# Reordering of weight loads and low-part splits around the first projection group in the front phase

A Trainium2 kernel in raw Bass, reviewed for correctness before it was run.

## The reference

~~~python
import jax, jax.numpy as jnp
from jax import lax
import numpy as np
D_MODEL = 1024
BATCH = 1
SEQ = 2048
DEPTH = 1
DEC_BATCH = 1
DEC_SEQ = 32
PAST_LEN = 1024
CHUNK = 64
D_MIX = D_MODEL
ML_HEADS = 4
ML_DIM = 128
ML_WIDTH = ML_HEADS * ML_DIM
SB_HEADS = 8
SB_DIM = 64
SB_WIDTH = SB_HEADS * SB_DIM
Q_BLOCK = 128
D_FF = 2816
CONV_W = 3
EPS = 1e-6
SPLIT_SIZES = (ML_WIDTH, ML_WIDTH, ML_WIDTH, ML_WIDTH, ML_HEADS, ML_HEADS, SB_WIDTH, SB_WIDTH, SB_WIDTH)
D_IN = 4 * ML_WIDTH + 2 * ML_HEADS + 3 * SB_WIDTH
kernel_name = "hymba_mlstm_stickbreaking_convffn_step"
def rmsnorm(x, w):
    xf = x.astype(jnp.float32)
    y = xf * lax.rsqrt(jnp.mean(xf * xf, axis=-1, keepdims=True) + EPS)
    return (y * w.astype(jnp.float32)).astype(x.dtype)
def adaln(c, w_ada, b_ada):
    mod = jax.nn.silu(c) @ w_ada + b_ada
    return jnp.split(mod[:, None, :], 6, axis=-1)
def split_proj(proj):
    idx, acc = [], 0
    for s in SPLIT_SIZES[:-1]:
        acc += s
        idx.append(acc)
    return jnp.split(proj, idx, axis=-1)
def mlstm_chunk(state, inp):
    C, n, m = state
    q, k, v, ig, lf = inp
    L = q.shape[2]
    b = jnp.cumsum(lf, axis=-1)
    causal = jnp.tril(jnp.ones((L, L), dtype=bool))
    d_log = jnp.where(causal, b[..., :, None] - b[..., None, :] + ig[..., None, :], -jnp.inf)
    inter = b + m[..., None]
    m_t = jnp.maximum(inter, jnp.max(d_log, axis=-1))
    w_intra = jnp.exp(d_log - m_t[..., None])
    w_inter = jnp.exp(inter - m_t)
    s = jnp.einsum('bhtd,bhsd->bhts', q, k) * w_intra
    num = w_inter[..., None] * jnp.einsum('bhtd,bhde->bhte', q, C) + jnp.einsum('bhts,bhse->bhte', s, v)
    den = w_inter * jnp.einsum('bhtd,bhd->bht', q, n) + jnp.sum(s, axis=-1)
    h = num / jnp.maximum(jnp.abs(den), jnp.exp(-m_t))[..., None]
    b_last = b[..., -1]
    w_k = b_last[..., None] - b + ig
    m_new = jnp.maximum(b_last + m, jnp.max(w_k, axis=-1))
    decay = jnp.exp(b_last + m - m_new)
    wk = jnp.exp(w_k - m_new[..., None])
    C_new = decay[..., None, None] * C + jnp.einsum('bhs,bhsd,bhse->bhde', wk, k, v)
    n_new = decay[..., None] * n + jnp.einsum('bhs,bhsd->bhd', wk, k)
    return (C_new, n_new, m_new), h
def mlstm_prompt(q, k, v, ig, lf):
    B, H, T, _ = q.shape
    nc = T // CHUNK
    def to_chunks(t):
        return jnp.moveaxis(t.reshape(t.shape[:2] + (nc, CHUNK) + t.shape[3:]), 2, 0)
    init = (jnp.zeros((B, H, ML_DIM, ML_DIM), jnp.float32),
            jnp.zeros((B, H, ML_DIM), jnp.float32),
            jnp.zeros((B, H), jnp.float32))
    state, h = lax.scan(mlstm_chunk, init, (to_chunks(q), to_chunks(k), to_chunks(v), to_chunks(ig), to_chunks(lf)))
    h = jnp.moveaxis(h, 0, 2).reshape(B, H, T, ML_DIM)
    return h, state
def stick_breaking_block(q, k, v, q_pos, k_pos):
    z = jnp.einsum('bhtd,bhsd->bhts', q, k).astype(jnp.float32) * (SB_DIM ** -0.5)
    mask = k_pos[None, :] < q_pos[:, None]
    log_beta = jnp.where(mask, jax.nn.log_sigmoid(z), -jnp.inf)
    log_1m = jnp.where(mask, jax.nn.log_sigmoid(-z), 0.0)
    rest = lax.cumsum(log_1m, axis=3, reverse=True) - log_1m
    a = jnp.exp(log_beta + rest)
    return jnp.einsum('bhts,bhsd->bhtd', a.astype(v.dtype), v)
def sb_prompt(q, k, v):
    B, H, T, d = q.shape
    nb = T // Q_BLOCK
    qb = jnp.moveaxis(q.reshape(B, H, nb, Q_BLOCK, d), 2, 0)
    k_pos = jnp.arange(T)
    def one_block(args):
        q_blk, start = args
        return stick_breaking_block(q_blk, k, v, start + jnp.arange(Q_BLOCK), k_pos)
    o = lax.map(one_block, (qb, jnp.arange(nb) * Q_BLOCK))
    return jnp.moveaxis(o, 0, 2).reshape(B, H, T, d)
def conv_ffn(h, conv_state, w_up, w_conv, b_conv, w_down):
    u = h @ w_up
    T = u.shape[1]
    padded = jnp.concatenate([conv_state.astype(u.dtype), u], axis=1)
    uc = sum(padded[:, j:j + T] * w_conv[j] for j in range(CONV_W)) + b_conv
    a, g = jnp.split(uc, 2, axis=-1)
    out = (jax.nn.silu(a) * g) @ w_down
    return out, padded[:, -(CONV_W - 1):]
def trunk_layer(x, c, p, ml_state=None, k_past=None, v_past=None, conv_state=None):
    B, T, _ = x.shape
    sh1, sc1, g1, sh2, sc2, g2 = adaln(c, p['w_ada'], p['b_ada'])
    h = rmsnorm(x, p['norm1_w']) * (1 + sc1) + sh1
    mq, mk, mv, mo, mi, mf, sq, sk, sv = split_proj(h @ p['w_in'])
    def heads(t, nh):
        return t.reshape(B, T, nh, -1).transpose(0, 2, 1, 3).astype(jnp.float32)
    q_a = heads(mq, ML_HEADS)
    k_a = heads(mk, ML_HEADS) * (ML_DIM ** -0.5)
    v_a = heads(mv, ML_HEADS)
    ig = (mi + p['b_ig']).astype(jnp.float32).transpose(0, 2, 1)
    lf = jax.nn.log_sigmoid((mf + p['b_fg']).astype(jnp.float32)).transpose(0, 2, 1)
    if ml_state is None:
        h_cell, ml_new = mlstm_prompt(q_a, k_a, v_a, ig, lf)
    else:
        st = tuple(s.astype(jnp.float32) for s in ml_state)
        ml_new, h_cell = mlstm_chunk(st, (q_a, k_a, v_a, ig, lf))
    h_cell = rmsnorm(h_cell.transpose(0, 2, 1, 3), p['ml_norm_w']).reshape(B, T, ML_WIDTH).astype(x.dtype)
    y_a = h_cell * jax.nn.sigmoid(mo)
    q_b = rmsnorm(sq.reshape(B, T, SB_HEADS, SB_DIM), p['sb_q_norm_w'])
    k_rows = rmsnorm(sk.reshape(B, T, SB_HEADS, SB_DIM), p['sb_k_norm_w'])
    v_rows = sv.reshape(B, T, SB_HEADS, SB_DIM)
    if k_past is None:
        o_b = sb_prompt(q_b.transpose(0, 2, 1, 3), k_rows.transpose(0, 2, 1, 3), v_rows.transpose(0, 2, 1, 3))
    else:
        P = k_past.shape[1]
        k_all = jnp.concatenate([k_past.astype(k_rows.dtype), k_rows], axis=1).transpose(0, 2, 1, 3)
        v_all = jnp.concatenate([v_past.astype(v_rows.dtype), v_rows], axis=1).transpose(0, 2, 1, 3)
        o_b = stick_breaking_block(q_b.transpose(0, 2, 1, 3), k_all, v_all, P + jnp.arange(T), jnp.arange(P + T))
    y_b = rmsnorm(o_b.transpose(0, 2, 1, 3).reshape(B, T, SB_WIDTH), p['sb_out_norm_w'])
    mix = jnp.concatenate([y_a, y_b], axis=-1) @ p['w_out']
    x = x + g1 * mix
    h2 = rmsnorm(x, p['norm2_w']) * (1 + sc2) + sh2
    if conv_state is None:
        conv_state = jnp.zeros((B, CONV_W - 1, 2 * D_FF), x.dtype)
    f_out, conv_new = conv_ffn(h2, conv_state, p['w_up'], p['w_conv'], p['b_conv'], p['w_down'])
    x = x + g2 * f_out
    return x, ml_new, k_rows, v_rows, conv_new
def setup_inputs(seed: int = 0) -> dict:
    key = jax.random.key(seed)
    ks = jax.random.split(key, 32)
    nrm = lambda k, shape: jax.random.normal(k, shape, jnp.float32)
    return {
        "x_prompt": nrm(ks[0], (BATCH, SEQ, D_MODEL)),
        "x_sample": nrm(ks[1], (DEC_BATCH, DEC_SEQ, D_MODEL)),
        "c_prompt": nrm(ks[2], (BATCH, D_MODEL)),
        "c_sample": nrm(ks[3], (DEC_BATCH, D_MODEL)),
        "state_mlstm_c": 0.1 * nrm(ks[4], (DEPTH, DEC_BATCH, ML_HEADS, ML_DIM, ML_DIM)),
        "state_mlstm_n": 0.5 * nrm(ks[5], (DEPTH, DEC_BATCH, ML_HEADS, ML_DIM)),
        "state_mlstm_m": 0.5 * nrm(ks[6], (DEPTH, DEC_BATCH, ML_HEADS)),
        "cache_sb_k": nrm(ks[7], (DEPTH, DEC_BATCH, PAST_LEN, SB_HEADS, SB_DIM)),
        "cache_sb_v": nrm(ks[8], (DEPTH, DEC_BATCH, PAST_LEN, SB_HEADS, SB_DIM)),
        "state_ffn_conv": nrm(ks[9], (DEPTH, DEC_BATCH, CONV_W - 1, 2 * D_FF)),
        "w_ada": 0.5 * D_MODEL ** -0.5 * nrm(ks[10], (DEPTH, D_MODEL, 6 * D_MODEL)),
        "b_ada": 0.01 * nrm(ks[11], (DEPTH, 6 * D_MODEL)),
        "norm1_w": 1.0 + 0.02 * nrm(ks[12], (DEPTH, D_MODEL)),
        "w_in": D_MODEL ** -0.5 * nrm(ks[13], (DEPTH, D_MODEL, D_IN)),
        "b_ig": 0.1 * nrm(ks[14], (DEPTH, ML_HEADS)),
        "b_fg": 3.0 + 0.5 * nrm(ks[15], (DEPTH, ML_HEADS)),
        "ml_norm_w": 1.0 + 0.02 * nrm(ks[16], (DEPTH, ML_HEADS, ML_DIM)),
        "sb_q_norm_w": 1.0 + 0.02 * nrm(ks[17], (DEPTH, SB_DIM)),
        "sb_k_norm_w": 1.0 + 0.02 * nrm(ks[18], (DEPTH, SB_DIM)),
        "sb_out_norm_w": 1.0 + 0.02 * nrm(ks[19], (DEPTH, SB_WIDTH)),
        "w_out": D_MIX ** -0.5 * nrm(ks[20], (DEPTH, D_MIX, D_MODEL)),
        "norm2_w": 1.0 + 0.02 * nrm(ks[21], (DEPTH, D_MODEL)),
        "w_up": D_MODEL ** -0.5 * nrm(ks[22], (DEPTH, D_MODEL, 2 * D_FF)),
        "w_conv": CONV_W ** -0.5 * nrm(ks[23], (DEPTH, CONV_W, 2 * D_FF)),
        "b_conv": 0.01 * nrm(ks[24], (DEPTH, 2 * D_FF)),
        "w_down": D_FF ** -0.5 * nrm(ks[25], (DEPTH, D_FF, D_MODEL)),
    }
def reference(x_prompt, x_sample, c_prompt, c_sample, state_mlstm_c, state_mlstm_n, state_mlstm_m,
              cache_sb_k, cache_sb_v, state_ffn_conv, w_ada, b_ada, norm1_w, w_in, b_ig, b_fg,
              ml_norm_w, sb_q_norm_w, sb_k_norm_w, sb_out_norm_w, w_out, norm2_w, w_up, w_conv,
              b_conv, w_down):
    weights = {"w_ada": w_ada, "b_ada": b_ada, "norm1_w": norm1_w, "w_in": w_in, "b_ig": b_ig,
               "b_fg": b_fg, "ml_norm_w": ml_norm_w, "sb_q_norm_w": sb_q_norm_w,
               "sb_k_norm_w": sb_k_norm_w, "sb_out_norm_w": sb_out_norm_w, "w_out": w_out,
               "norm2_w": norm2_w, "w_up": w_up, "w_conv": w_conv, "b_conv": b_conv, "w_down": w_down}
    y_p, y_s = x_prompt, x_sample
    pc, pn, pm, pk, pv, pf = [], [], [], [], [], []
    sc, sn, sm, sk, sv, sf = [], [], [], [], [], []
    for l in range(DEPTH):
        p = {name: w[l] for name, w in weights.items()}
        y_p, (c_new, n_new, m_new), k_new, v_new, f_new = trunk_layer(y_p, c_prompt, p)
        pc.append(c_new); pn.append(n_new); pm.append(m_new); pk.append(k_new); pv.append(v_new); pf.append(f_new)
        y_s, (c_new, n_new, m_new), k_new, v_new, f_new = trunk_layer(
            y_s, c_sample, p, (state_mlstm_c[l], state_mlstm_n[l], state_mlstm_m[l]),
            cache_sb_k[l], cache_sb_v[l], state_ffn_conv[l])
        sc.append(c_new); sn.append(n_new); sm.append(m_new); sk.append(k_new); sv.append(v_new); sf.append(f_new)
    return (y_p, y_s,
            jnp.stack(pc), jnp.stack(pn), jnp.stack(pm), jnp.stack(pk), jnp.stack(pv), jnp.stack(pf),
            jnp.stack(sc), jnp.stack(sn), jnp.stack(sm), jnp.stack(sk), jnp.stack(sv), jnp.stack(sf))
_drawn_inputs = setup_inputs
def setup_inputs(seed=0):
    import zlib
    import numpy as np
    out = dict(_drawn_inputs(seed))
    spreads = {}
    factors = {'cache_sb_k': 4.362,
     'b_fg': 2.693,
     'ml_norm_w': 8.0,
     'sb_q_norm_w': 8.0,
     'sb_k_norm_w': 2.823,
     'sb_out_norm_w': 8.0,
     'norm2_w': 2.784,
     'b_conv': 8.0}
    for name, (base, spread) in spreads.items():
        noise = np.random.default_rng([zlib.crc32(name.encode()), seed]).standard_normal(out[name].shape)
        drawn = base * np.exp(spread * noise) if base else spread * noise
        out[name] = __import__('jax').numpy.asarray(drawn.astype(out[name].dtype))
    for name, factor in factors.items():
        out[name] = (out[name] * factor).astype(out[name].dtype)
    return out
~~~

## The kernel before

This version deadlocked:

~~~text
DeadlockException: Deadlock detected!
simulate(): machine quiescent with 52 timeline(s) still parked — deadlock:
  core 0 I-133: parked on SemWait { wait: SyncWait { sync_type: semaphore, id: 132, ant_name: Some("psum_taken_33"), wait_mode: sem_ge_imm, wait_value: Some(16), wait_reg: None }, receive_overhead_ns: 0 }
  core 0 I-1586: parked on SemWait { wait: SyncWait { sync_type: semaphore, id: 151, ant_name: Some("gates_summed_52"), wait_mode: sem_ge_imm, wait_value: Some(1), wait_reg: None }, receive_overhead_ns: 7 }
  core 0 I-1588: parked on DeviceAcquire { device: Engine { engine: DVE, component: WAIT_STAGE }, role: OTHER, parts: DeviceParts { mask: 65535, mode: 0 } }
  core 0 I-1590: parked on DeviceAcquire { device: Engine { engine: DVE, component: WAIT_STAGE }, role: OTHER, parts: DeviceParts { mask: 65535, mode: 0 } }
  core 0 I-1592: parked on DeviceAcquire { device: Engine { engine: DVE, component: WAIT_STAGE }, role: OTHER, parts: DeviceParts { mask: 65535, mode: 0 } }
  core 0 I-2170: parked on SemWait { wait: SyncWait { sync_type: semaphore, id: 128, ant_name: Some("w_high_29"), wait_mode: sem_ge_imm, wait_value: Some(9), wait_reg: None }, receive_overhead_ns: 35 }
  core 0 I-2172: parked on DeviceAcquire { device: Engine { engine: Pool, component: WAIT_STAGE }, role: OTHER, parts: DeviceParts { mask: 65535, mode: 0 } }
[cut]
~~~

Parts that the change does not touch are left out, as marked.

~~~python
from contextlib import ExitStack
import numpy as np
import concourse.bass as bass
from concourse import mybir
F32 = mybir.dt.float32
F32R = mybir.dt.float32r
ACT = mybir.ActivationFunctionType
ALU = mybir.AluOpType
AX = mybir.AxisListType
P = 128
D = 1024
KD = D // P
SEQ, DEC, PAST = 2048, 32, 1024
NPT = SEQ // P
NT = NPT + 1
TOK = NT * P
MH, MD = 4, 128
SH, SD = 8, 64
W5 = 512
FF = 2816
NF = FF // P
EPS = 1e-6
FAR = -1e30
NPB = PAST // P
NMOD = 2 * KD
# ... lines 26 to 37 left out
class Kernel:
# ... lines 39 to 41 left out
    def sem(self, name):
        self.nsem += 1
        self.own.append(self.nc.alloc_semaphore(f"{name}_{self.nsem}"))
# ... lines 45 to 51 left out
    def scratch(self, name, shape, dt=F32):
        self.d[name] = self.nc.dram_tensor(name, shape, dt, kind="Internal").ap()
        return self.d[name]
def sbuf(nc, ctx, name, shape, dt=F32):
    return ctx.enter_context(nc.sbuf_tensor(name, shape, dt))
def psum(nc, ctx, name, shape):
    return ctx.enter_context(nc.psum_tensor(name, shape, F32))
# ... lines 59 to 73 left out
def front(k, c, gc, dec):
    nc, d = k.nc, k.d
    NG, NN = 7, 2
    FIRST = (NG - NN) * NT
    NQ = NG * KD
    NR, NW, NS, NB, NX = 2, 12, 3, 4, 3
    AHEAD = NW - KD
    BY_ACT = 4
    HN = MH * NT
    last = NT - 1
    spans = [(n * W5, W5) for n in range(SEQ // W5)] + [(SEQ, P)]
    small_in, zero, sig_ready, silu_ready, mod_summed, rows_ready, mod_turned, mod_ready, lead, scale1 = k.sems(
        "small_loaded", "constants_set", "sigmoid_ready", "silu_ready", "mod_summed", "mod_rows_ready", "mod_turned",
        "mod_ready", "scale_plus_one", "scale_ready")
    ada_in = [k.sem(f"w_ada_loaded{n}") for n in range(4)]
    x_in = [k.sem(f"x_loaded{n}") for n in range(NX)]
    squared, std1_ready, rstd1_ready, x_scaled, x_turned, act_part, dve_part, h_high, h_low = k.sems(
        "x_squared", "x_std", "x_rstd", "x_scaled", "x_turned", "h_act_part", "h_dve_part", "h_high", "h_low")
    raw_in = [k.sem(f"w_raw_loaded{n}") for n in range(NR)]
    w_high, w_low, w_used, summed, taken = k.sems("w_high", "w_low", "w_used", "projected", "psum_taken")
    stored = [k.sem(f"proj_stored{n}") for n in range(NS)]
    squares, reduced, std_ready, rstd_ready, scaled, weighted, q_scaled, turned, turn_taken = k.sems(
        "squares", "reduced", "std_ready", "rstd_ready", "scaled", "weighted", "q_weight_scaled", "qk_turned", "turn_taken")
    turn_low, low_stored = k.sems("turn_low", "low_stored")
    turn_stored = [k.sem("turn_stored0"), k.sem("turn_stored1")]
    wg_high, wg_low, gates_summed, gates_taken, gates_stored = k.sems(
        "wg_high", "wg_low", "gates_summed", "gates_taken", "gates_stored")
    (rows_set, rows_in, biased, abs_ready, e_ready, l_ready, lf_ready, run_ready, ends_turned, ends_taken, joined, cut, ends_ready,
     before_ready, before_turned, before_taken, m_ready, u_ready, dl_ready, w_ready, diag_ready, w_turned, dec_summed, cols_taken,
     rows_stored, init_ready, m_kept, norms_in) = k.sems(
        "rows_set", "rows_loaded", "gates_biased", "abs_ready", "exp_ready", "ln_ready", "log_forget_ready", "running_ready",
        "ends_turned", "ends_taken", "ends_joined", "ends_cut", "ends_ready", "before_ready", "before_turned", "before_taken",
        "m_ready", "u_ready", "decay_ready", "weights_ready", "diagonal_ready", "weights_turned", "decay_summed", "columns_taken",
        "rows_stored", "initial_ready", "last_kept", "norm_weights_loaded")
    with ExitStack() as s:
        with ExitStack() as early:
            h_plain = [sbuf(nc, early, f"h1_plain{n}", [P, KD, TOK]) for n in range(2)]
            xs = sbuf(nc, early, "px", [P, NX + 1, D])
        hH = sbuf(nc, s, "h1H", [P, KD, TOK], F32R)
        hL = sbuf(nc, s, "h1L", [P, KD, TOK], F32R)
        late = sbuf(nc, s, "plate", [P, NW - KD, 2, W5], F32R)
        ring = sbuf(nc, s, "pring", [P, KD, 2, W5], F32R)
        raw = sbuf(nc, s, "praw", [P, NR, W5])
        stage = sbuf(nc, s, "pstage", [P, NS, W5])
        turnbuf = sbuf(nc, s, "pturn", [P, 3, W5], F32R)
        nst = sbuf(nc, s, "pnst", [P, 2, 3, SH])
        nw = sbuf(nc, s, "pnw", [P, 2, SD])
        st = sbuf(nc, s, "pst", [P, NX, 3])
        cT = sbuf(nc, s, "pcT", [P, KD, 2])
        sg = sbuf(nc, s, "psg", [P, KD, 2])
        n1 = sbuf(nc, s, "pn1", [P, KD])
        wg = sbuf(nc, s, "pwg", [P, KD, 8])
        wgH = sbuf(nc, s, "pwgH", [P, KD, 8], F32R)
        wgL = sbuf(nc, s, "pwgL", [P, KD, 8], F32R)
        gb = sbuf(nc, s, "pgb", [HN, 2])
        gcol = sbuf(nc, s, "pgcol", [HN, 2])
        ones = sbuf(nc, s, "pones", [HN, P])
        dd = sbuf(nc, s, "pdd", [HN, HN])
        ends = sbuf(nc, s, "pends", [1, 2, MH, NT])
        m0 = sbuf(nc, s, "pm0", [1, MH])
        m_end = sbuf(nc, s, "pm_end", [1, 2, MH])
        pad = sbuf(nc, s, "ppad", [8, P - DEC])
        acc = psum(nc, s, "pacc", [P, NB, W5])
        R = psum(nc, s, "pR", [P, 4, W5])
        block = s.enter_context(nc.Block())
        ada = h_plain[1][:, :, 0:4 * W5]
        bias, rows = h_plain[0][0:2, 0, 0:4 * W5], h_plain[0][0:2, 1, 0:4 * W5]
        x = lambda t: xs[:, t % NX]
        junk = xs[:, NX]
        xT = lambda t: R[:, 2 * (t % 2):2 * (t % 2) + 2].rearrange("p b n -> p (b n)")
        which = lambda t: slice(int(t == NPT), int(t == NPT) + 1)
        h_raw = lambda t: h_plain[1][:, :, tok(t)]
        qH = lambda m: turnbuf[:, m % 2].rearrange("p (j e) -> p j e", e=P)
        qL = turnbuf[:, 2].rearrange("p (j e) -> p j e", e=P)
        sq, pT = R[:, 0:2], R[:, 2].rearrange("p (j e) -> p j e", e=P)
        g_out = lambda n, w: turnbuf[0:8, n % 3, 0:w].bitcast(F32)
        grow = lambda n: turnbuf[0:HN, n // 4, n % 4 * P:(n % 4 + 1) * P].bitcast(F32)
        IG, FG, AB, LF, B, RUN, M, U, G, W0, W1, W2 = (grow(n) for n in range(12))
        init, cut_b = ends[:, 0], ends[:, 1]
        end_a, end_b, end_m, before = (row[0:1, 0:HN].rearrange("o (h n) -> o h n", n=NT) for row in (FG, AB, LF, W1))
        flat = lambda row: row.rearrange("o h n -> o (h n)")
        by_row = lambda ap: ap.rearrange("h (n t) -> (h n) t", t=P)
        def normed(n):
            return n >= FIRST
        def weight(q, part):
            slot = q % NW
            return ring[:, slot, part] if slot < KD else late[:, slot - KD, part]
        def stage_free(eng, n):
            at_least(eng, stored[n % NS], 16 * (n // NS))
        @block.sync
        def _(sp):
            def load_x(t):
                at_least(sp, x_turned, t - NX + 1)
                sp.dma_start(x(t), d["x_all"][tok(t), :]).then_inc(x_in[t % NX], 16)
            def load_w(q):
                g, kk = divmod(q, KD)
                at_least(sp, w_low, q - NR + 1)
                sp.dma_start(raw[:, q % NR], d["w_in7"][g, kk * P:(kk + 1) * P, :]).then_inc(raw_in[q % NR], 16)
            def store(n):
                g, t = divmod(n, NT)
                if normed(n):
                    sp.wait_ge(weighted, n - FIRST + 1)
                else:
                    sp.wait_ge(taken, n + 1)
                sp.dma_start(d["proj_out"][g, tok(t), :], stage[:, n % NS]).then_inc(stored[n % NS], 16)
            sp.dma_start(cT[:], d["c_T"]).then_inc(small_in, 16)
            for t in range(NX):
                load_x(t)
            src = d["w_ada"].rearrange("(k p) n -> p k n", p=P)
            for n in range(4):
                sp.dma_start(ada[:, :, n * W5:(n + 1) * W5], src[:, :, n * W5:(n + 1) * W5]).then_inc(ada_in[n], 16)
                load_w(2 * n)
                load_w(2 * n + 1)
            for t in range(NT):
                if t + NX < NT:
                    load_x(t + NX)
                store(t)
            for g in range(1, NG + 1):
                if g == 1:
                    for kk in range(KD):
                        load_w(KD + kk)
                if g == NG:
                    break
                for t in range(NT):
                    if t % 2 == 0 and t // 2 < AHEAD + NR and g + 1 < NG:
                        load_w((g + 1) * KD + t // 2)
                    store(g * NT + t)
                for kk in range(AHEAD + NR, KD):
                    if g + 1 < NG:
                        load_w((g + 1) * KD + kk)
            for n in range(NS):
                sp.wait_ge(stored[n], 16 * len(range(n, NG * NT, NS)))
        @block.scalar
        def _(act):
            copy = lambda to, at: nc.scalar.activation(to, at, ACT.Copy)
            def spread(t):
                act.wait_ge(x_in[t % NX], 16 * (t // NX) + 16)
                at_least(act, x_scaled, t - NX + 1)
                nc.scalar.activation(junk, x(t), ACT.Square, accum_out=st[:, t % NX, 0:1]).then_inc(squared, 1)
                act.wait_ge(squared, t + 1)
                nc.scalar.activation(st[:, t % NX, 1:2], st[:, t % NX, 0:1], ACT.Sqrt, bias=c["eps"][:],
                                     scale=1.0 / D).then_inc(std1_ready, 1)
            def split(q):
                act.wait_ge(raw_in[q % NR], 16 * (q // NR) + 16)
                if q >= NW:
                    g, kk = divmod(q - NW, KD)
                    if kk < KD - 1:
                        act.wait_ge(w_used, g * (KD - 1) + kk + 1)
                    else:
                        act.wait_ge(summed, (g + 1) * NT)
                elif q >= KD:
                    act.wait_ge(x_turned, NT)
                copy(weight(q, 0), raw[:, q % NR]).then_inc(w_high, 1)
            def shift(t):
                act.wait_ge(x_turned, t + 1)
                act.wait_ge(scale1, 1)
                for kk in range(BY_ACT):
                    op = nc.scalar.activation(h_raw(t)[:, kk], xT(t)[:, kk * P:(kk + 1) * P], ACT.Identity,
                                              bias=c["mod"][:, kk, which(t)], scale=c["A1"][:, kk, which(t)])
                op.then_inc(act_part, 1)
                act.wait_ge(act_part, t + 1)
                act.wait_ge(dve_part, t + 1)
                copy(hH[:, :, tok(t)], h_raw(t)).then_inc(h_high, 1)
            def take(n):
                g, t = divmod(n, NT)
                stage_free(act, n)
                if normed(n):
                    at_least(act, turned, n - FIRST - NS + 1)
                act.wait_ge(summed, n + 1)
                nc.scalar.activation(stage[:, n % NS], acc[:, n % NB],
                                     ACT.Sigmoid if g == NG - NN - 1 else ACT.Copy).then_inc(taken, 1)
            def std(m):
                act.wait_ge(reduced, m + 1)
                nc.scalar.activation(nst[:, m % 2, 1], nst[:, m % 2, 0], ACT.Sqrt, bias=c["eps"][:],
                                     scale=1.0 / SD).then_inc(std_ready, 1)
            def take_turned(m):
                act.wait_ge(turned, m + 1)
                at_least(act, turn_stored[m % 2], 16 * (m // 2))
                if m == 0:
                    act.wait_ge(rows_stored, 48)
                copy(qH(m), pT).then_inc(turn_taken, 1)
            def log_forget():
                act.preload_act_table_set("natural_log_exp_and_others")
                act.wait_ge(abs_ready, 1)
                nc.scalar.activation(AB, AB, ACT.Exp, scale=-1.0).then_inc(e_ready, 1)
                act.wait_ge(e_ready, 1)
                nc.scalar.activation(AB, AB, ACT.Ln, bias=1.0).then_inc(l_ready, 1)
            def row_weights():
                act.wait_ge(m_ready, 1)
                nc.scalar.activation(W2, M, ACT.Exp, scale=-1.0).then_inc(w_ready, 1)
                act.wait_ge(u_ready, 2)
                act.wait_ge(before_taken, 1)
                nc.scalar.activation(W0, U, ACT.Exp, bias=gcol[:, 0:1]).then_inc(w_ready, 1)
                act.wait_ge(dl_ready, 1)
                nc.scalar.activation(W1, G, ACT.Exp, bias=gcol[:, 1:2]).then_inc(w_ready, 1)
            act.dma_start(bias, d["b_ada"][:, 0:4 * W5].to_broadcast([2, 4 * W5])).then_inc(small_in, 16)
            act.dma_start(n1[:], d["norm1_T"]).then_inc(small_in, 16)
            act.dma_start(c["norm2"][:], d["norm2_T"]).then_inc(small_in, 16)
            act.dma_start(wg[:], d["w_gate"].rearrange("(k p) n -> p k n", p=P)).then_inc(small_in, 16)
            act.wait_ge(small_in, 80)
            nc.scalar.activation(sg[:], cT[:], ACT.Sigmoid).then_inc(sig_ready, 1)
            act.wait_ge(zero, 9)
            for t in range(NX):
                spread(t)
            copy(wgH[:], wg[:]).then_inc(wg_high, 1)
            for q in range(KD):
                split(q)
            for t in range(2):
                shift(t)
            spread(NX)
            for t in range(NT):
                if t == last - 1:
                    for q in range(KD, NW):
                        split(q)
                take(t)
                if t + 2 < NT:
                    shift(t + 2)
                if t + 4 < NT:
                    spread(t + 4)
            for q in range(NW, 2 * KD):
                split(q)
            for g in range(1, NG):
                for t in range(NT):
                    n = g * NT + t
                    m = n - FIRST
                    if m >= 2:
                        take_turned(m - 2)
                    take(n)
                    if normed(n):
                        std(m)
                    if t % 2 == 1 and t // 2 < AHEAD and g + 1 < NG:
                        split((g + 1) * KD + t // 2)
                    if (g, t) == (2, 2):
# ... lines 307 to 309 left out
                for kk in range(AHEAD, KD):
                    if g + 1 < NG:
                        split((g + 1) * KD + kk)
            for m in range(NN * NT - 2, NN * NT):
# ... lines 314 to 395 left out
                                ALU.mult).then_inc(scaled, 1)
                dve.wait_ge(scaled, m + 1)
                g = m // NT
                v.tensor_tensor(heads, heads, nw[:, g:g + 1, :].to_broadcast([P, SH, SD]), ALU.mult).then_inc(weighted, 1)
            dve.wait_ge(sig_ready, 1)
            v.tensor_tensor(c["silu_c"][:], cT[:], sg[:], ALU.mult).then_inc(silu_ready, 1)
            for t in range(NX):
                scale_rows(t)
            dve.wait_ge(wg_high, 1)
            v.tensor_tensor(wgL[:], wg[:], wgH[:].bitcast(F32), ALU.subtract).then_inc(wg_low, 1)
            dve.wait_ge(small_in, 80)
            for n in range(4):
                dve.wait_ge(mod_summed, n + 1)
                at = slice(n * W5, (n + 1) * W5)
                v.tensor_tensor(rows[:, at], acc[0:2, n], bias[:, at], ALU.add).then_inc(rows_ready, 1)
            dve.wait_ge(mod_turned, 1)
            v.tensor_copy(c["mod"][:, 0:NMOD], acc[:, 0, 0:2 * NMOD].rearrange("p (j c) -> p j c", c=2)).then_inc(mod_ready, 1)
            dve.wait_ge(mod_ready, 1)
            v.tensor_scalar(c["A1"][:], c["mod"][:, KD:2 * KD, :], 1.0, None, ALU.add).then_inc(lead, 1)
            dve.wait_ge(lead, 1)
            v.tensor_tensor(c["A1"][:], c["A1"][:], n1[:].unsqueeze(2).to_broadcast([P, KD, 2]), ALU.mult).then_inc(scale1, 1)
            dve.wait_ge(scale1, 1)
            for t in range(2):
                shift(t)
            for t in range(NT):
                if t + 2 < NT:
                    shift(t + 2)
                if t + 3 < NT:
                    scale_rows(t + 3)
            for n, (a, w) in enumerate(spans):
                dve.wait_ge(gates_summed, n + 1)
                at_least(dve, gates_stored, 16 * (n - 2))
                w = min(w, SEQ + DEC - a)
                v.tensor_copy(g_out(n, w), R[0:8, n % 4, 0:w]).then_inc(gates_taken, 1)
            gate_log()
            gate_ends()
            gate_rows()
            gate_columns()
            dve.wait_ge(norms_in, 16)
            v.tensor_scalar(nw[:, 0], nw[:, 0], SD ** -0.5, None, ALU.mult).then_inc(q_scaled, 1)
            dve.wait_ge(q_scaled, 1)
            for m in range(NN * NT):
                if m >= 2:
                    turned_low(m - 2)
                norm(m)
            for m in range(NN * NT - 2, NN * NT):
                turned_low(m)
        @block.gpsimd
        def _(pool):
            g_ = nc.gpsimd
            def split_low(q):
                pool.wait_ge(w_high, q + 1)
                g_.tensor_tensor(weight(q, 1), raw[:, q % NR], weight(q, 0).bitcast(F32), ALU.subtract).then_inc(w_low, 1)
            def low(t):
                pool.wait_ge(h_high, t + 1)
                g_.tensor_tensor(hL[:, :, tok(t)], h_raw(t), hH[:, :, tok(t)].bitcast(F32), ALU.subtract).then_inc(h_low, 1)
            def store_gates():
                for n, (a, w) in enumerate(spans):
                    pool.wait_ge(gates_taken, n + 1)
                    w = min(w, SEQ + DEC - a)
                    pool.dma_start(d["gates_d"][:, a:a + w], g_out(n, w)).then_inc(gates_stored, 16)
                pool.dma_start(d["gates_d"][:, SEQ + DEC:], pad[:]).then_inc(gates_stored, 16)
                pool.wait_ge(gates_stored, 96)
                pool.dma_start(IG, by_row(d["gates_d"][0:MH, :])).then_inc(rows_in, 16)
                pool.dma_start(FG, by_row(d["gates_d"][MH:2 * MH, :])).then_inc(rows_in, 16)
            def store_rows():
                pool.wait_ge(u_ready, 2)
                pool.dma_start(by_row(d["ug_d"][0]), G).then_inc(rows_stored, 16)
                pool.dma_start(by_row(d["ug_d"][1]), U).then_inc(rows_stored, 16)
                pool.wait_ge(m_kept, 1)
                pool.dma_start(d["m_out"].rearrange("n h o -> o (n h)"), m_end[:].rearrange("o n h -> o (n h)")
                               ).then_inc(rows_stored, 16)
            def store_turned(m):
                g, t = divmod(m, NT)
                pool.wait_ge(turn_low, m + 1)
                to = [d["qk_T"][g, half, :, :, tok(t)].rearrange("(j a) e t -> (a e) j t", a=2) for half in range(2)]
                pool.dma_start(to[0], qH(m).bitcast(F32)).then_inc(turn_stored[m % 2], 16)
                pool.dma_start(to[1], qL.bitcast(F32)).then_inc(low_stored, 16)
            g_.memset(c["ident"][:], 0.0).then_inc(zero, 1)
            g_.memset(c["eps"][:], EPS).then_inc(zero, 1)
            g_.memset(c["farc"][:], 0.0).then_inc(zero, 1)
            g_.memset(c["nones"][:], -1.0).then_inc(zero, 1)
            pool.wait_ge(zero, 4)
            sel = g_.affine_select
            sel(out=c["ident"][:], in_=c["ident"][:], compare_op=ALU.not_equal, fill=1.0, base=0,
                pattern=[[-1, P]], channel_multiplier=1).then_inc(zero, 1)
            sel(out=junk[:, 0:P], in_=c["farc"][:], compare_op=ALU.is_gt, fill=FAR, base=0,
                pattern=[[1, P]], channel_multiplier=-1).then_inc(zero, 1)
            sel(out=c["farc"][:], in_=c["farc"][:], compare_op=ALU.is_ge, fill=FAR, base=0,
                pattern=[[1, P]], channel_multiplier=-1).then_inc(zero, 1)
            pool.wait_ge(zero, 7)
            g_.tensor_copy(c["far_r"][:], junk[:, 0:P]).then_inc(zero, 1)
            g_.tensor_copy(c["ident_r"][:], c["ident"][:]).then_inc(zero, 1)
            g_.memset(ones[:], 1.0).then_inc(rows_set, 1)
            g_.memset(init, FAR).then_inc(rows_set, 1)
            g_.memset(cut_b, 0.0).then_inc(rows_set, 1)
            g_.memset(pad[:], 1e4).then_inc(rows_set, 1)
            pool.wait_ge(rows_set, 4)
            g_.memset(init[:, :, 0:1], 0.0).then_inc(rows_set, 1)
            g_.memset(cut_b[:, :, 0:1], FAR).then_inc(rows_set, 1)
            g_.memset(cut_b[:, :, NPT:], FAR).then_inc(rows_set, 1)
            sel(out=pad[:], in_=pad[:], compare_op=ALU.is_ge, fill=FAR, base=-MH,
                pattern=[[0, P - DEC]], channel_multiplier=1).then_inc(rows_set, 1)
            pool.wait_ge(rows_set, 8)
            pool.dma_start(gb[:], d["b_gates"]).then_inc(rows_in, 16)
            pool.dma_start(m0[:], d["m_init"].rearrange("h o -> o h")).then_inc(rows_in, 16)
            pool.dma_start(nw[:], d["sb_norms"]).then_inc(norms_in, 16)
            for q in range(KD):
                split_low(q)
            for t in range(NT):
                if t == last:
                    for q in range(KD, NW):
                        split_low(q)
                low(t)
            for q in range(NW, 2 * KD):
                split_low(q)
            store_gates()
            for g in range(1, NG):
                for t in range(NT):
                    m = g * NT + t - FIRST
                    if t % 2 == 1 and t // 2 < AHEAD and g + 1 < NG:
                        split_low((g + 1) * KD + t // 2)
                    if m >= 2:
                        store_turned(m - 2)
                    if (g, t) == (2, 15):
                        store_rows()
                for kk in range(AHEAD, KD):
                    if g + 1 < NG:
                        split_low((g + 1) * KD + kk)
            for m in range(NN * NT - 2, NN * NT):
                store_turned(m)
            for u in range(2):
                pool.wait_ge(turn_stored[u], 16 * NN * NT // 2)
            pool.wait_ge(low_stored, 16 * NN * NT)
            pool.wait_ge(rows_stored, 48)
        @block.tensor
        def _(pe):
            mm_, turn_ = nc.tensor.matmul, nc.tensor.transpose
            def turn_x(t):
                pe.wait_ge(x_scaled, t + 1)
                at_least(pe, act_part, t - 1)
                at_least(pe, dve_part, t - 1)
                for kk in range(KD):
                    op = turn_(xT(t)[:, kk * P:(kk + 1) * P], x(t)[:, kk * P:(kk + 1) * P], c["ident"][:])
                op.then_inc(x_turned, 1)
            def modulate():
                pe.wait_ge(silu_ready, 1)
                for n in range(4):
                    pe.wait_ge(ada_in[n], 16)
                    for kk in range(KD):
                        op = mm_(acc[0:2, n], c["silu_c"][:, kk, :], ada[:, kk, n * W5:(n + 1) * W5], start=(kk == 0),
                                 stop=(kk == KD - 1))
                    op.then_inc(mod_summed, 1)
                pe.wait_ge(rows_ready, 4)
                for j in range(NMOD):
                    op = turn_(acc[:, 0, 2 * j:2 * j + 2], rows[:, j * P:(j + 1) * P], c["ident"][0:2, 0:2])
                op.then_inc(mod_turned, 1)
            def project(n):
                g, t = divmod(n, NT)
                at_least(pe, taken, n - NB + 1)
                if g == 0:
                    pe.wait_ge(h_low, t + 1)
                for kk in range(KD):
                    q = g * KD + kk
                    if t == 0:
                        pe.wait_ge(w_low, q + 1)
                    for part, (h, w) in enumerate(((hH, 0), (hL, 0), (hH, 1))):
                        op = mm_(acc[:, n % NB], h[:, kk, tok(t)], weight(q, w), start=(kk == 0 and part == 0),
                                 stop=(kk == KD - 1 and part == 2))
                    if t == last and kk < KD - 1:
                        op.then_inc(w_used, 1)
                op.then_inc(summed, 1)
            def gates():
                pe.wait_ge(wg_low, 1)
                pe.wait_ge(dve_part, NT)
                pe.wait_ge(act_part, NT)
                for n, (a, w) in enumerate(spans):
                    at_least(pe, gates_taken, n - 3)
                    for kk in range(KD):
                        for part, (wt, h) in enumerate(((wgH, hH), (wgH, hL), (wgL, hH))):
                            op = mm_(R[0:8, n % 4, 0:w], wt[:, kk], h[:, kk, a:a + w], start=(kk == 0 and part == 0),
                                     stop=(kk == KD - 1 and part == 2))
                    op.then_inc(gates_summed, 1)
            def turn_ends():
                pe.wait_ge(run_ready, 2)
                turn_(R[0:1, 0, 0:HN], RUN[:, P - 1:P], c["ident"][0:HN, 0:HN])
                turn_(R[0:1, 0, P:P + HN], B[:, P - 1:P], c["ident"][0:HN, 0:HN]).then_inc(ends_turned, 1)
            def turn_before():
                pe.wait_ge(before_ready, 2)
                turn_(R[0:HN, 1, 0:1], flat(before), c["ident"][0:1, 0:1]).then_inc(before_turned, 1)
            def turn_weights():
                pe.wait_ge(w_ready, 3)
                for q, row in enumerate((W0, W1, W2)):
                    op = turn_(R[:, 2, q * P:q * P + HN], row, c["ident"][0:HN, 0:HN])
                op.then_inc(w_turned, 1)
                pe.wait_ge(diag_ready, 1)
                mm_(R[:, 3, 0:HN], c["nones"][0:HN, :], dd[:], start=True, stop=True).then_inc(dec_summed, 1)
            def turn(m):
                n = FIRST + m
                pe.wait_ge(weighted, m + 1)
                at_least(pe, turn_low, m)
                for j in range(4):
                    op = turn_(pT[:, j], stage[:, n % NS, j * P:(j + 1) * P], c["ident"][:])
                op.then_inc(turned, 1)
            pe.wait_ge(zero, 9)
            turn_x(0)
            turn_x(1)
            modulate()
            for t in range(NT):
                project(t)
                if t + 2 < NT:
                    turn_x(t + 2)
            gates()
            for g in range(1, NG):
                for t in range(NT):
                    project(g * NT + t)
                    m = g * NT + t - FIRST
                    if m >= 2:
                        turn(m - 2)
                    if (g, t) == (2, 7):
                        turn_ends()
                    if (g, t) == (2, 10):
                        turn_before()
                    if (g, t) == (3, 1):
                        turn_weights()
            for m in range(NN * NT - 2, NN * NT):
                turn(m)
def attention(k, c):
    nc, d = k.nc, k.d
    W4, NPB1 = 4, NPB + 1
    PROMPT, SAMPLE, KEYS, QUERIES = range(4)
    heads = [[(PROMPT, h, i, g) for i in range(NPT) for g in reversed(range(i // W4 + 1))] for h in range(SH)]
    PER = len(heads[0])
# ... lines 629 to 633 left out
    N = len(items)
    scored = [n for n in range(N) if items[n][0] in (PROMPT, SAMPLE)]
    rank = {n: m for m, n in enumerate(scored)}
    M = len(scored)
# ... lines 638 to 640 left out
    NR = len(tops)
    before = lambda h: sum(items[n][0] == SAMPLE or items[n][1] < h for n in scored if items[n][0] != SAMPLE or h > 3)
    NZ, NX, RB, RS, RA, RC, RO = 3, 2, 4, 8, 4, 4, 8
# ... lines 644 to 651 left out
    with ExitStack() as s:
        Q = sbuf(nc, s, "aq", [P, 2, 2, SEQ], F32R)
        K = sbuf(nc, s, "ak", [P, 2, SEQ], F32R)
        V = sbuf(nc, s, "av", [P, 2, NPT, SD])
        B = sbuf(nc, s, "aB", [P, RB, W5])
        S = sbuf(nc, s, "aS", [P, RS, W5])
        C = sbuf(nc, s, "aC", [P, RC, SEQ + 1])
        A = sbuf(nc, s, "aA", [P, RA, W5])
# ... lines 660 to 668 left out
        Z = psum(nc, s, "a_z", [P, NZ, W5])
        X = psum(nc, s, "a_x", [P, NX, W5])
        O = psum(nc, s, "a_out", [P, 2, W5])
# ... lines 672 to 680 left out
        def top(n):
            return rank[n] in tops
        def last(n):
            return rank[n] in last_of
        def prompt_row(n):
# ... lines 686 to 779 left out
        def _(dve):
# ... lines 781 to 792 left out
            def out(n, m):
                if not last(n):
                    return
                dve.wait_ge(av_done, m + 1)
# ... lines 797 to 883 left out
def mlstm(k, c, gc, dec, w_out):
    nc, d = k.nc, k.d
    MA = MD + 1
# ... lines 887 to 900 left out
    NM = 6 * KD - NMOD
    with ExitStack() as s:
# ... lines 903 to 907 left out
        LG = sbuf(nc, s, "mLG", [2, 2, MH, P])
        RU = sbuf(nc, s, "mRU", [2, 2, MH, P])
        ks = sbuf(nc, s, "mks", [P, 2, MH, MD])
        qw = sbuf(nc, s, "mqw", [P, 2, MH, MD])
        VI = sbuf(nc, s, "mVI", [P, 2, MH, MA])
        VU = sbuf(nc, s, "mVU", [P, 2, MH, MA])
        T = sbuf(nc, s, "mT", [P, 2, 3, MH, P])
        DM = sbuf(nc, s, "mDM", [P, MH, P])
        WX = sbuf(nc, s, "mWX", [P, MH, P])
        SW = sbuf(nc, s, "mSW", [P, 2, MH, P])
        C = [sbuf(nc, s, "mC0", [P, MH, MA]), sbuf(nc, s, "mC1", [P, MH, MA])]
        dn = sbuf(nc, s, "mdn", [P, 4, MH])
        H = sbuf(nc, s, "mH", [P, 2, MH, MD])
# ... lines 921 to 1072 left out
        def _(pe):
# ... lines 1074 to 1107 left out
            def numerator(chunk):
                t, u, r = chunk
                last = isinstance(t, int) and t == NPT
                state = C[1] if last else C[0]
                pe.wait_ge(qw_taken, t + 1)
                at_least(pe, h_ready, t)
                if last:
                    pe.wait_ge(state_in, 16)
                elif isinstance(t, int) and t == 0:
# ... lines 1117 to 1148 left out
def output_projection(k, c, raw):
# ... lines 1150 to 1157 left out
    BY_ACT = 4
# ... lines 1159 to 1377 left out
def ffn_up(k, c, hH, hL):
    nc, d = k.nc, k.d
    NV = 5
    WT = (SEQ + DEC) // NV
    NU = 2 + SEQ + 2 + DEC
# ... lines 1383 to 1392 left out
    with ExitStack() as s:
# ... lines 1394 to 1396 left out
        U = sbuf(nc, s, "fU", [P, 2, NU])
        V = sbuf(nc, s, "fV", [P, 2, SEQ + DEC])
# ... lines 1399 to 1578 left out
def ffn_down(k, c):
    nc, d = k.nc, k.d
    NR = 8
    raw_in = [k.sem(f"w_raw_loaded{n}") for n in range(NR)]
    act_in = [k.sem("act_loaded0"), k.sem("act_loaded1")]
    x_in = [k.sem("x1_loaded0"), k.sem("x1_loaded1")]
# ... lines 1585 to 1588 left out
    with ExitStack() as s:
        raw = sbuf(nc, s, "draw", [P, NR, W5])
        wH = sbuf(nc, s, "dwH", [P, NF, W5], F32R)
        wL = sbuf(nc, s, "dwL", [P, NF, W5], F32R)
# ... lines 1593 to 1616 left out
        def weights_split(eng, half, kk):
            q = half * NF + kk
            eng.wait_ge(w_high, q + 1)
            (nc.gpsimd if kk % 2 == 0 else nc.vector).tensor_tensor(
                wL[:, kk], raw[:, q % NR], wH[:, kk].bitcast(F32), ALU.subtract).then_inc(w_low[kk % 2], 1)
        @block.sync
        def _(sp):
            def weights(half, kk):
                q = half * NF + kk
                if q >= NR:
                    sp.wait_ge(w_low[kk % 2], (q - NR) // 2 + 1)
                sp.dma_start(raw[:, q % NR], d["w_down"][kk * P:(kk + 1) * P, half * W5:(half + 1) * W5])\
                    .then_inc(raw_in[q % NR], 16)
            def load(i):
                if not i.first:
# ... lines 1632 to 1646 left out
            half_tiles(sp, 0, load, start=1)
            for kk in range(NR):
                weights(1, kk)
            load(Tile(1, 0, 0, 0))
            for kk in range(NR, NF):
                weights(1, kk)
            half_tiles(sp, 1, load, start=1)
# ... lines 1654 to 1672 left out
        def _(act):
            def split(half):
                for kk in range(NF):
                    q = half * NF + kk
                    act.wait_ge(raw_in[q % NR], 16 * (q // NR) + 16)
                    if half and kk < NF - 1:
                        act.wait_ge(w_used, kk + 1)
                    elif half:
                        act.wait_ge(down_done, NT)
                    nc.scalar.activation(wH[:, kk], raw[:, q % NR], ACT.Copy).then_inc(w_high, 1)
            def high(i):
                act.wait_ge(act_in[i.b], 16 * i.r + 16)
# ... lines 1685 to 1785 left out
OUTS = {
# ... lines 1787 to 1838 left out
def kernel(**inputs):
# ... lines 1840 to 1843 left out
    dram = {n: nc.dram_tensor(n, a.shape, mybir.dt.from_np(a.dtype), kind="ExternalInput").ap() for n, a in arrays.items()}
    for n, shape in OUTS.items():
        dram[n] = nc.dram_tensor(n, shape, F32, kind="ExternalOutput").ap()
# ... lines 1847 to 1850 left out
~~~

## The change

The front phase streams seven groups of eight weight blocks through a two-slot raw buffer, splits each block into a high part on the Scalar engine and a low part on GpSimd, and keeps twelve blocks resident so that the next group's first four can be ready early. The change moves the loads of blocks 8 to 15 to fit where their consumers stand. Blocks 8 and 9 are loaded as soon as the raw slots free up, 10 and 11 after the store of tile 14, and 12 to 15 after the last store of the group. GpSimd now finishes every `low(t)` before it takes the low parts of blocks 8 to 15, so the last tile's activations no longer wait behind weight work.

~~~diff
--- before.py
+++ after.py
@@ -183,18 +183,20 @@
             for n in range(4):
                 sp.dma_start(ada[:, :, n * W5:(n + 1) * W5], src[:, :, n * W5:(n + 1) * W5]).then_inc(ada_in[n], 16)
                 load_w(2 * n)
                 load_w(2 * n + 1)
+            for q in range(KD, KD + NR):
+                load_w(q)
             for t in range(NT):
                 if t + NX < NT:
                     load_x(t + NX)
                 store(t)
-            for g in range(1, NG + 1):
-                if g == 1:
-                    for kk in range(KD):
-                        load_w(KD + kk)
-                if g == NG:
-                    break
+                if t == last - 2:
+                    for q in range(KD + NR, NW):
+                        load_w(q)
+            for q in range(NW, 2 * KD):
+                load_w(q)
+            for g in range(1, NG):
                 for t in range(NT):
                     if t % 2 == 0 and t // 2 < AHEAD + NR and g + 1 < NG:
                         load_w((g + 1) * KD + t // 2)
                     store(g * NT + t)
@@ -502,13 +504,10 @@
             pool.dma_start(nw[:], d["sb_norms"]).then_inc(norms_in, 16)
             for q in range(KD):
                 split_low(q)
             for t in range(NT):
-                if t == last:
-                    for q in range(KD, NW):
-                        split_low(q)
                 low(t)
-            for q in range(NW, 2 * KD):
+            for q in range(KD, 2 * KD):
                 split_low(q)
             store_gates()
             for g in range(1, NG):
                 for t in range(NT):
~~~

## The check

The check is the build for the chip, then a run in the instruction-level simulator with its race detector on. The run must end, and the outputs must be finite and agree with the reference within bounds. The ways it can end:

A. it passes
B. a data race: two accesses to the same memory (SBUF, PSUM or DRAM) that nothing orders, a PSUM bank conflict among them
C. a semaphore race: a wait that different increments can meet, or an increment or clear that is not ordered with a wait and can change what the wait sees
D. deadlock or hang: instructions wait on each other for ever, whether the build finds the cycle, the simulator stops, or the run times out
E. NaN or inf turns up in an output or on the way
F. wrong values: finite, but they differ from the reference by more than the check allows
G. a read of memory that was never written or still holds another tile's data, or an access out of bounds
H. the build refuses the kernel: no space, an operand or instruction that the hardware rules do not allow, or a check of the builder such as low-precision accumulation
I. the chip stops the program with an error

## The review, before the run

**The old cycle.** The Scalar engine at `t == last - 1` ran `split(8)`, which needed a load that the sync queue issued only after `store(16)`. `store(15)` waits for `taken` 16, which comes from `take(15)`, after that split. The dump agrees: `psum_taken` at 16 and `w_high` at 9.

**New order, with counts.**
- `load_w(q)` waits for `w_low >= q - 1`. `load_w(8)` and `load_w(9)` need 7 and 8. Those come from `split_low(0..7)`, which need only earlier loads and `split(0..7)`. No store or later `load_x` is involved.
- `load_w(10)` is issued after `store(14)`, which needs `taken` 15, and it waits for `w_low` 9. GpSimd reaches `split_low(8)` after `low(16)`, which needs `h_high` 17. `shift(16)` runs in the Scalar loop at t = 14, before the splits at t = 15. `split(8)` needs `x_turned` 17, and `turn_x(16)` follows `project(14)`. This closes.
- `split(10)` waits for `raw_in[0]` at 96, the sixth load of slot 0 (0, 2, 4, 6, 8, 10). `load_w(11)` needs `w_low` 10, which is `split_low(9)` after `split(9)`. No cycle.
- `take(15)` and `take(16)` need stores 12 and 13, both issued before the sync queue stops at `load_w(10)`. `project(16)` needs `h_low` 17, given before `split_low(8)`.
- `load_w(12)` follows `store(16)` and needs `w_low` 11. `split(12..15)` need `w_used` 1 to 4, which `project(16)` gives. `project(17)` then needs `w_low` 9 to 16. GpSimd gives all of these before `store_gates()`.

**Later groups.** In group 1, `load_w(18)` at t = 4 needs `w_low` 17 from t = 1, and `load_w(21)` at t = 10 needs 20 from t = 7. Blocks 22 and 23 load after the loop, once `split_low(20)` and `split_low(21)` have run. `split(20)` needs `w_used` 8, the first release of group 1's last tile. The pattern repeats, and `g + 1 < NG` stops it.

**Buffer reuse.**
- `late` is 16 KiB and takes the place of `xs`, also 16 KiB. `split(8..11)` wait for `x_turned` at NT, which covers the three x slots. The `junk` slot was last written by `spread(16)`, whose `squared` wait precedes on the same engine. GpSimd's part 1 follows through `w_high`.
- `raw`: each reload waits for the `w_low` of the slot's previous block, which implies that `w_high` read it too.
- Weight slots: `split` waits for `w_used`, or `summed` for kk = 7, of block q - 12. `w_used` is raised after all three passes. PE reads only after `w_low`.
- `hL` lies on `h_plain[1]`. `low(t)` works in place after `h_high`, which follows both shift parts.
- PSUM: `gates()` waits for `act_part` and `dve_part` at 17 before writing R, and bank 0 is reused after `gates_taken` 1. `acc` is freed by `taken`, four banks deep.

**Gates path.** GpSimd reaches `store_gates()` after `split_low(15)`, which does not depend on the gates. DVE needs `gates_stored` 16 and 32 for the fourth and fifth spans, and GpSimd supplies them. `gates_stored` 96 is five spans plus the pad.

**Least trust.** `at_least(dve, gates_stored, 16 * (n - 2))` counts up to three stores on one semaphore, although other rotating buffers have one semaphore per slot. The Trainium skill's page "DMA: Bandwidth & Descriptors" says that two DMAs in flight on one semaphore can fill each other's count. If the detector treats stores of one queue as unordered, this wait is a semaphore race. The change does not touch the line, but the deadlocked run stopped before it.

**Numerics and shapes.** No operand, dtype or shape changes, and the same operations run with the same data. The earlier version built and reached simulation, so space and operand rules hold. The omitted gate and norm code, and the later phases, could not be read in full.

Chances: A 76%, B 5%, C 7%, D 5%, E 1%, F 3%, G 1%, H 1%, I 1%.

Forecast: A.

## The result

The version failed with a semaphore race.

~~~text
SemaphoreRace: DVE (I-1593) waits for semaphore $153 gates_stored_54 >= 16, which can be met by Pool (I-2188) (incremented it to 16) and also by Pool (I-2192) (incremented it to 48): on hardware the wait may pass after either.
~~~

## The repair

A later version passed the same check. Against the failing version:

~~~diff
--- before.py
+++ after.py
@@ -90,20 +90,21 @@
     squared, std1_ready, rstd1_ready, x_scaled, x_turned, act_part, dve_part, h_high, h_low = k.sems(
         "x_squared", "x_std", "x_rstd", "x_scaled", "x_turned", "h_act_part", "h_dve_part", "h_high", "h_low")
     raw_in = [k.sem(f"w_raw_loaded{n}") for n in range(NR)]
     w_high, w_low, w_used, summed, taken = k.sems("w_high", "w_low", "w_used", "projected", "psum_taken")
     stored = [k.sem(f"proj_stored{n}") for n in range(NS)]
     squares, reduced, std_ready, rstd_ready, scaled, weighted, q_scaled, turned, turn_taken = k.sems(
         "squares", "reduced", "std_ready", "rstd_ready", "scaled", "weighted", "q_weight_scaled", "qk_turned", "turn_taken")
     turn_low, low_stored = k.sems("turn_low", "low_stored")
     turn_stored = [k.sem("turn_stored0"), k.sem("turn_stored1")]
-    wg_high, wg_low, gates_summed, gates_taken, gates_stored = k.sems(
-        "wg_high", "wg_low", "gates_summed", "gates_taken", "gates_stored")
+    wg_high, wg_low, gates_summed, gates_taken, pad_stored = k.sems(
+        "wg_high", "wg_low", "gates_summed", "gates_taken", "pad_stored")
+    gates_stored = [k.sem(f"gates_stored{n}") for n in range(3)]
     (rows_set, rows_in, biased, abs_ready, e_ready, l_ready, lf_ready, run_ready, ends_turned, ends_taken, joined, cut, ends_ready,
      before_ready, before_turned, before_taken, m_ready, u_ready, dl_ready, w_ready, diag_ready, w_turned, dec_summed, cols_taken,
      rows_stored, init_ready, m_kept, norms_in) = k.sems(
         "rows_set", "rows_loaded", "gates_biased", "abs_ready", "exp_ready", "ln_ready", "log_forget_ready", "running_ready",
         "ends_turned", "ends_taken", "ends_joined", "ends_cut", "ends_ready", "before_ready", "before_turned", "before_taken",
         "m_ready", "u_ready", "decay_ready", "weights_ready", "diagonal_ready", "weights_turned", "decay_summed", "columns_taken",
         "rows_stored", "initial_ready", "last_kept", "norm_weights_loaded")
     with ExitStack() as s:
         with ExitStack() as early:
@@ -420,19 +421,19 @@
             for t in range(2):
                 shift(t)
             for t in range(NT):
                 if t + 2 < NT:
                     shift(t + 2)
                 if t + 3 < NT:
                     scale_rows(t + 3)
             for n, (a, w) in enumerate(spans):
                 dve.wait_ge(gates_summed, n + 1)
-                at_least(dve, gates_stored, 16 * (n - 2))
+                at_least(dve, gates_stored[n % 3], 16 * (n // 3))
                 w = min(w, SEQ + DEC - a)
                 v.tensor_copy(g_out(n, w), R[0:8, n % 4, 0:w]).then_inc(gates_taken, 1)
             gate_log()
             gate_ends()
             gate_rows()
             gate_columns()
             dve.wait_ge(norms_in, 16)
             v.tensor_scalar(nw[:, 0], nw[:, 0], SD ** -0.5, None, ALU.mult).then_inc(q_scaled, 1)
             dve.wait_ge(q_scaled, 1)
@@ -449,21 +450,23 @@
                 pool.wait_ge(w_high, q + 1)
                 g_.tensor_tensor(weight(q, 1), raw[:, q % NR], weight(q, 0).bitcast(F32), ALU.subtract).then_inc(w_low, 1)
             def low(t):
                 pool.wait_ge(h_high, t + 1)
                 g_.tensor_tensor(hL[:, :, tok(t)], h_raw(t), hH[:, :, tok(t)].bitcast(F32), ALU.subtract).then_inc(h_low, 1)
             def store_gates():
                 for n, (a, w) in enumerate(spans):
                     pool.wait_ge(gates_taken, n + 1)
                     w = min(w, SEQ + DEC - a)
-                    pool.dma_start(d["gates_d"][:, a:a + w], g_out(n, w)).then_inc(gates_stored, 16)
-                pool.dma_start(d["gates_d"][:, SEQ + DEC:], pad[:]).then_inc(gates_stored, 16)
-                pool.wait_ge(gates_stored, 96)
+                    pool.dma_start(d["gates_d"][:, a:a + w], g_out(n, w)).then_inc(gates_stored[n % 3], 16)
+                pool.dma_start(d["gates_d"][:, SEQ + DEC:], pad[:]).then_inc(pad_stored, 16)
+                for n in range(3):
+                    pool.wait_ge(gates_stored[n], 16 * len(range(n, len(spans), 3)))
+                pool.wait_ge(pad_stored, 16)
                 pool.dma_start(IG, by_row(d["gates_d"][0:MH, :])).then_inc(rows_in, 16)
                 pool.dma_start(FG, by_row(d["gates_d"][MH:2 * MH, :])).then_inc(rows_in, 16)
             def store_rows():
                 pool.wait_ge(u_ready, 2)
                 pool.dma_start(by_row(d["ug_d"][0]), G).then_inc(rows_stored, 16)
                 pool.dma_start(by_row(d["ug_d"][1]), U).then_inc(rows_stored, 16)
                 pool.wait_ge(m_kept, 1)
                 pool.dma_start(d["m_out"].rearrange("n h o -> o (n h)"), m_end[:].rearrange("o n h -> o (n h)")
                                ).then_inc(rows_stored, 16)
~~~

## Why

**The fault.** It lies in the buffer that carries the gate columns to DRAM. `spans` holds five entries: four of 512 columns and one of 128. DVE copies span n out of PSUM into `turnbuf[0:8, n % 3, 0:w]`, and GpSimd stores that slot with

`pool.dma_start(d["gates_d"][:, a:a + w], g_out(n, w)).then_inc(gates_stored, 16)`

All five stores and the pad store raise one semaphore. DVE guards the reuse of a slot with `at_least(dve, gates_stored, 16 * (n - 2))`. The value is 16 only at n = 3, so the reported wait is the one for the fourth span. That span goes into slot 0 and must know that store 0 has finished.

**Which stores can be in flight.** Copies 0, 1 and 2 get values of zero or less from that line, so they need no store. The body of `at_least` is left out, but such a value demands nothing. Each store waits only for `gates_taken`, and `store_gates()` has no wait for an earlier store until `gates_stored` 96. Stores 0, 1 and 2 can therefore all be outstanding when DVE reaches the wait. Store 3 cannot, since it needs `gates_taken` 4, which the guarded copy itself raises.

Three stores take the count to 16, 32 and 48. The code means "store 0 has finished", but a count of 16 says only that 16 units arrived from some mix of the three. The tool says this: the wait "can be met by Pool (I-2188) (incremented it to 16) and also by Pool (I-2192) (incremented it to 48)". The wait for 32 at n = 4 has the same defect, with stores 0 to 3 possibly outstanding. The message does not reach it.

**Relation to the change.** The reordering did not create this; the gate lines are the same in both versions. The earlier dump shows an instruction parked on `gates_summed_52` at 1, so that run stopped before any gate column was copied. In the new run the semaphore reached 48, so GpSimd had passed all the splits before `store_gates()`. The later version keeps the new order and passes. The reordering therefore removed the deadlock and uncovered an older fault.

**The repair.** Three lines cure it:
- `gates_stored = [k.sem(f"gates_stored{n}") for n in range(3)]`;
- the store's `.then_inc(gates_stored[n % 3], 16)`;
- DVE's `at_least(dve, gates_stored[n % 3], 16 * (n // 3))`.

At n = 3 DVE waits for 16 on semaphore 0. Only stores 0 and 3 raise it, and store 3 comes after the guarded copy. At n = 4 the same holds for stores 1 and 4 on semaphore 1. Each of these two waits can be met by one store alone. This orders the reuse of the slot and does not merely quiet the checker.

The closing waits follow from the split: 32, 32 and 16 on the three semaphores and 16 on `pad_stored`, which add up to the old 96. The old wait for 96 asked for every increment, so it was not ambiguous. Whether the pad needed its own semaphore is not shown. Leaving it on a slot's semaphore with a matching final count was not run.

**Not settled.** The tool names the first and third increments and not the one to 32; the reason is not shown. No run shows wrong data in `gates_d`.

## On a chip

It can do harm on a chip: the Trainium skill's page "DMA: Bandwidth & Descriptors" says that for a DMA issued from GpSimd each of 16 engines posts its own +1, and that DMAs sharing a semaphore can fill each other's count, which it reports as stale data observed in one test program. DVE could then write the fourth span into slot 0 while store 0 is still reading it, putting gate values of later tokens into the first 512 columns of `gates_d`. No chip run is shown, and how often the timing would expose the overlap is not known.

## The review in hindsight

The review named the cause but chose another letter. Under "Least trust" it pointed at `at_least(dve, gates_stored, 16 * (n - 2))`, cited the right rule, and noted that the deadlocked run had stopped before the line. It then left the question open with "If the detector treats stores of one queue as unordered, this wait is a semaphore race", gave C 7% and forecast A.

That condition could largely be answered from the page it had cited and from the wording of letter C, "a wait that different increments can meet". The same skill page says that completion is not ordered between DMAs, and that one semaphore is needed per slot in flight.

The earlier step "DVE needs `gates_stored` 16 and 32 for the fourth and fifth spans, and GpSimd supplies them" checked only that the count is reached. It did not ask which stores could reach it. Listing the stores issued before `gates_taken` 4 gives three, none of which waits for another to finish, so 16 is ambiguous. The review had noted that other buffers have one semaphore per slot, as in `stored = [k.sem(f"proj_stored{n}") for n in range(NS)]`, and gave that contrast too little weight.

The trace of the load order was right: the run reached the gate stores, and the repaired version passes with that order unchanged.

## What to carry to other kernels

For every wait on a DMA semaphore, list the DMAs that may be outstanding before the wait passes. If more than one raises the semaphore, none of them waits for another to finish, and the wait is below the count that all of them together would bring it to, the count does not say which has finished; give each buffer slot its own semaphore and repeat the listing for each one. When a change removes a deadlock, check the code behind the old stopping point as if it were new, since the deadlocked run did not exercise it.
